# The dt projection of the SSD layer: packed weight layout, product matmuls and the transpose back to tokens

A Trainium2 kernel in Tile, reviewed for correctness before it was run.

## The reference

~~~python
import jax, jax.numpy as jnp
from jax import lax
import numpy as np
D_MODEL = 2048
BATCH = 1
SEQ = 256
DEPTH = 2
N_A_LAYERS = DEPTH // 2
N_B_LAYERS = DEPTH - N_A_LAYERS
SSD_EXPAND = 2
SSD_D_INNER = SSD_EXPAND * D_MODEL
SSD_HEAD_DIM = 64
SSD_N_HEADS = SSD_D_INNER // SSD_HEAD_DIM
SSD_N_GROUPS = 8
SSD_HEADS_PER_GROUP = SSD_N_HEADS // SSD_N_GROUPS
SSD_D_STATE = 128
SSD_CONV_W = 4
SSD_CHUNK = 256
SSD_BC_DIM = SSD_N_GROUPS * SSD_D_STATE
SSD_CONV_DIM = SSD_D_INNER + 2 * SSD_BC_DIM
SSD_IN_DIM = SSD_D_INNER + SSD_CONV_DIM + SSD_N_HEADS
DIL_PATTERNS = ((128, 1), (512, 4), (2048, 16))
DIL_N_GROUPS = len(DIL_PATTERNS)
DIL_HEADS = 8
DIL_HEAD_DIM = 128
DIL_Q_WIDTH = DIL_N_GROUPS * DIL_HEADS * DIL_HEAD_DIM
DIL_OUT_WIDTH = DIL_HEADS * DIL_HEAD_DIM
DIL_IN_DIM = DIL_Q_WIDTH + DIL_OUT_WIDTH
DIL_KV_DIM = 2 * DIL_Q_WIDTH
DIL_BLOCK = 128
DEEPNORM_ALPHA = (2 * DEPTH) ** 0.25
DEEPNORM_BETA = (8 * DEPTH) ** -0.25
LN_EPS = 1e-5
RMS_EPS = 1e-5
kernel_name = "hybrid_yoco_ssd_dilated_alibi_deepnorm"
def _layer_norm(x, g, b):
    xf = x.astype(jnp.float32)
    mu = jnp.mean(xf, -1, keepdims=True)
    var = jnp.mean(jnp.square(xf - mu), -1, keepdims=True)
    return ((xf - mu) * lax.rsqrt(var + LN_EPS)).astype(x.dtype) * g + b
def _adaln(c, w, b):
    mod = jax.nn.silu(c) @ w + b
    shift, scale, gate = jnp.split(mod, 3, axis=-1)
    return shift[:, None, :], scale[:, None, :], gate[:, None, :]
def _causal_depthwise_conv(x, w, b):
    y = lax.conv_general_dilated(
        x, w[:, None, :], window_strides=(1,), padding=[(SSD_CONV_W - 1, 0)],
        dimension_numbers=("NWC", "WIO", "NWC"), feature_group_count=x.shape[-1])
    return y + b
def _ssd_chunked(xdt, dtA, Bm, Cm):
    f32 = jnp.float32
    bsz, L = xdt.shape[:2]
    G, K, P, N = SSD_N_GROUPS, SSD_HEADS_PER_GROUP, SSD_HEAD_DIM, SSD_D_STATE
    Lp = -(-L // SSD_CHUNK) * SSD_CHUNK
    nc = Lp // SSD_CHUNK
    def chunks(a):
        a = jnp.pad(a, [(0, 0), (0, Lp - L)] + [(0, 0)] * (a.ndim - 2))
        a = a.reshape((bsz, nc, SSD_CHUNK) + a.shape[2:])
        return jnp.moveaxis(a, 1, 0)
    xs = chunks(xdt.reshape(bsz, L, G, K, P).astype(f32))
    As = chunks(dtA.reshape(bsz, L, G, K).astype(f32))
    Bs = chunks(Bm.astype(f32))
    Cs = chunks(Cm.astype(f32))
    causal = jnp.tril(jnp.ones((SSD_CHUNK, SSD_CHUNK), bool))[None, :, :, None, None]
    def step(state, inp):
        xc, ac, bc, cc = inp
        acum = jnp.cumsum(ac, axis=1)
        seg = acum[:, :, None] - acum[:, None, :]
        decay = jnp.exp(jnp.where(causal, seg, -jnp.inf))
        cb = jnp.einsum("blgn,bsgn->blsg", cc, bc)
        y_diag = jnp.einsum("blsgk,bsgkp->blgkp", cb[..., None] * decay, xc)
        y_off = jnp.einsum("blgn,bgkpn->blgkp", cc, state) * jnp.exp(acum)[..., None]
        tail = jnp.exp(acum[:, -1:] - acum)
        new_state = (state * jnp.exp(acum[:, -1])[..., None, None]
                     + jnp.einsum("bsgn,bsgkp->bgkpn", bc, xc * tail[..., None]))
        return new_state, y_diag + y_off
    state0 = jnp.zeros((bsz, G, K, P, N), f32)
    _, ys = lax.scan(step, state0, (xs, As, Bs, Cs))
    ys = jnp.moveaxis(ys, 0, 1).reshape(bsz, Lp, SSD_N_HEADS * P)
    return ys[:, :L]
def _ssd_mixer(h, in_w, conv_w, conv_b, dt_bias, A_log, D_skip, norm_g, out_w):
    bsz, L, _ = h.shape
    proj = h @ in_w
    z, xBC, dt = jnp.split(proj, [SSD_D_INNER, SSD_D_INNER + SSD_CONV_DIM], axis=-1)
    xBC = jax.nn.silu(_causal_depthwise_conv(xBC, conv_w, conv_b))
    xs, Bm, Cm = jnp.split(xBC, [SSD_D_INNER, SSD_D_INNER + SSD_BC_DIM], axis=-1)
    xs = xs.reshape(bsz, L, SSD_N_HEADS, SSD_HEAD_DIM)
    Bm = Bm.reshape(bsz, L, SSD_N_GROUPS, SSD_D_STATE)
    Cm = Cm.reshape(bsz, L, SSD_N_GROUPS, SSD_D_STATE)
    dt = jax.nn.softplus((dt + dt_bias).astype(jnp.float32))
    A = -jnp.exp(A_log.astype(jnp.float32))
    y = _ssd_chunked(xs * dt[..., None], dt * A, Bm, Cm)
    y = y + (xs * D_skip[:, None]).reshape(bsz, L, SSD_D_INNER)
    y = y * jax.nn.silu(z.astype(jnp.float32))
    yg = y.reshape(bsz, L, SSD_N_GROUPS, -1)
    yg = yg * lax.rsqrt(jnp.mean(jnp.square(yg), -1, keepdims=True) + RMS_EPS)
    y = yg.reshape(bsz, L, SSD_D_INNER).astype(h.dtype) * norm_g
    return y @ out_w
def _alibi_slopes():
    n = DIL_N_GROUPS * DIL_HEADS
    s = 2.0 ** (-8.0 * np.arange(1, n + 1) / n)
    return jnp.asarray(s.reshape(DIL_N_GROUPS, DIL_HEADS), dtype=jnp.float32)
def _dilated_window_attention(q, k, v, window, dilation, slopes):
    f32 = jnp.float32
    bsz, L, H, E = q.shape
    span = window // dilation
    M = -(-L // (dilation * DIL_BLOCK)) * DIL_BLOCK
    nb = M // DIL_BLOCK
    pad = M * dilation - L
    def to_blocks(a):
        a = jnp.pad(a, [(0, 0), (0, pad), (0, 0), (0, 0)])
        a = a.reshape(bsz, M, dilation, H, E).transpose(0, 2, 1, 3, 4)
        return a.reshape(bsz, dilation, nb, DIL_BLOCK, H, E)
    def with_prev(a):
        prev = jnp.pad(a[:, :, :-1], [(0, 0), (0, 0), (1, 0), (0, 0), (0, 0), (0, 0)])
        return jnp.concatenate([prev, a], axis=3)
    qb = to_blocks(q)
    kb = with_prev(to_blocks(k))
    vb = with_prev(to_blocks(v))
    s = jnp.einsum("brnqhe,brnkhe->brnhqk", qb, kb,
                   preferred_element_type=f32) * (E ** -0.5)
    qi = jnp.arange(DIL_BLOCK)[:, None]
    kj = jnp.arange(2 * DIL_BLOCK)[None, :]
    delta = qi + DIL_BLOCK - kj
    valid = (delta >= 0) & (delta <= span)
    first = (jnp.arange(nb) == 0)[:, None, None]
    valid = valid[None] & ~(first & (kj < DIL_BLOCK)[None])
    alibi = -slopes[:, None, None] * (delta * dilation).astype(f32)[None]
    s = jnp.where(valid[None, None, :, None], s + alibi[None, None, None], -jnp.inf)
    m = jnp.max(s, -1, keepdims=True)
    p = jnp.exp(s - m)
    den = jnp.sum(p, -1)
    o = jnp.einsum("brnhqk,brnkhe->brnqhe", p, vb.astype(f32))
    o = o / jnp.moveaxis(den, 3, 4)[..., None]
    lse = jnp.moveaxis(m[..., 0] + jnp.log(den), 3, 4)
    def from_blocks(a):
        a = a.reshape((bsz, dilation, M) + a.shape[4:])
        a = jnp.moveaxis(a, 1, 2).reshape((bsz, M * dilation) + a.shape[3:])
        return a[:, :L]
    return from_blocks(o), from_blocks(lse)
def _shared_kv(x, kv_w):
    bsz, L, _ = x.shape
    k, v = jnp.split(x @ kv_w, 2, axis=-1)
    shp = (bsz, L, DIL_N_GROUPS, DIL_HEADS, DIL_HEAD_DIM)
    return k.reshape(shp), v.reshape(shp)
def _dilated_mixer(h, k_sh, v_sh, in_w, out_w):
    bsz, L, _ = h.shape
    q, z = jnp.split(h @ in_w, [DIL_Q_WIDTH], axis=-1)
    q = q.reshape(bsz, L, DIL_N_GROUPS, DIL_HEADS, DIL_HEAD_DIM)
    slopes = _alibi_slopes()
    outs, lses = [], []
    for g, (window, dilation) in enumerate(DIL_PATTERNS):
        o, lse = _dilated_window_attention(q[:, :, g], k_sh[:, :, g], v_sh[:, :, g],
                                           window, dilation, slopes[g])
        outs.append(o)
        lses.append(lse)
    o = jnp.stack(outs, 2)
    wts = jax.nn.softmax(jnp.stack(lses, 2), axis=2)
    o = jnp.einsum("blghe,blgh->blhe", o, wts).reshape(bsz, L, DIL_OUT_WIDTH)
    o = o.astype(h.dtype) * jax.nn.silu(z)
    return o @ out_w
def setup_inputs(seed: int = 0) -> dict:
    key = jax.random.key(seed)
    ks = jax.random.split(key, 20)
    f32 = jnp.float32
    nA, nB, D = N_A_LAYERS, N_B_LAYERS, D_MODEL
    nrm = lambda k, shp, sc: jax.random.normal(k, shp, f32) * sc
    dt0 = jnp.exp(jax.random.uniform(ks[8], (nA, SSD_N_HEADS), f32,
                                     np.log(1e-3), np.log(1e-1)))
    return {
        "x": nrm(ks[0], (BATCH, SEQ, D), 1.0),
        "c": nrm(ks[1], (BATCH, D), 1.0),
        "ada_w": nrm(ks[2], (DEPTH, D, 3 * D), 0.1 * D ** -0.5),
        "ada_b": nrm(ks[3], (DEPTH, 3 * D), 0.01),
        "ln_g": 1.0 + nrm(ks[4], (DEPTH, D), 0.01),
        "ln_b": nrm(ks[5], (DEPTH, D), 0.01),
        "a_in_w": nrm(ks[6], (nA, D, SSD_IN_DIM), D ** -0.5),
        "a_conv_w": nrm(ks[7], (nA, SSD_CONV_W, SSD_CONV_DIM), SSD_CONV_W ** -0.5),
        "a_conv_b": nrm(ks[9], (nA, SSD_CONV_DIM), 0.01),
        "a_dt_bias": dt0 + jnp.log(-jnp.expm1(-dt0)),
        "a_A_log": jnp.log(jax.random.uniform(ks[10], (nA, SSD_N_HEADS), f32, 1.0, 16.0)),
        "a_D": 1.0 + nrm(ks[11], (nA, SSD_N_HEADS), 0.01),
        "a_norm_g": 1.0 + nrm(ks[12], (nA, SSD_D_INNER), 0.01),
        "a_out_w": nrm(ks[13], (nA, SSD_D_INNER, D), DEEPNORM_BETA * SSD_D_INNER ** -0.5),
        "kv_w": nrm(ks[14], (D, DIL_KV_DIM), D ** -0.5),
        "b_in_w": nrm(ks[15], (nB, D, DIL_IN_DIM), D ** -0.5),
        "b_out_w": nrm(ks[16], (nB, DIL_OUT_WIDTH, D), DEEPNORM_BETA * DIL_OUT_WIDTH ** -0.5),
    }
def reference(x, c, ada_w, ada_b, ln_g, ln_b, a_in_w, a_conv_w, a_conv_b, a_dt_bias,
              a_A_log, a_D, a_norm_g, a_out_w, kv_w, b_in_w, b_out_w):
    k_sh, v_sh = None, None
    for layer in range(DEPTH):
        shift, scale, gate = _adaln(c, ada_w[layer], ada_b[layer])
        h = x * (1.0 + scale) + shift
        if layer < N_A_LAYERS:
            i = layer
            y = _ssd_mixer(h, a_in_w[i], a_conv_w[i], a_conv_b[i], a_dt_bias[i],
                           a_A_log[i], a_D[i], a_norm_g[i], a_out_w[i])
        else:
            i = layer - N_A_LAYERS
            y = _dilated_mixer(h, k_sh, v_sh, b_in_w[i], b_out_w[i])
        x = _layer_norm(DEEPNORM_ALPHA * x + (1.0 + gate) * y, ln_g[layer], ln_b[layer])
        if layer == N_A_LAYERS - 1:
            k_sh, v_sh = _shared_kv(x, kv_w)
    return x
_drawn_inputs = setup_inputs
def setup_inputs(seed=0):
    import zlib
    import numpy as np
    out = dict(_drawn_inputs(seed))
    spreads = {}
    factors = {'ada_b': 6.572, 'ln_g': 4.032, 'ln_b': 3.886, 'a_conv_b': 8.0, 'a_D': 8.0, 'a_norm_g': 8.0}
    for name, (base, spread) in spreads.items():
        noise = np.random.default_rng([zlib.crc32(name.encode()), seed]).standard_normal(out[name].shape)
        drawn = base * np.exp(spread * noise) if base else spread * noise
        out[name] = __import__('jax').numpy.asarray(drawn.astype(out[name].dtype))
    for name, factor in factors.items():
        out[name] = (out[name] * factor).astype(out[name].dtype)
    return out
~~~

## The kernel before

This version passed the check below.

Parts that the change does not touch are left out, as marked.

~~~python
import heapq
import random
from contextlib import ExitStack
import numpy as np
import concourse.bass as bass
import concourse.tile as tile
from concourse import mybir
from concourse._compat import with_exitstack
F32 = mybir.dt.float32
F32R = mybir.dt.float32r
I32 = mybir.dt.int32
AF = mybir.ActivationFunctionType
ALU = mybir.AluOpType
AX = mybir.AxisListType
PSUM = bass.MemoryType.PSUM
DRAM = bass.MemoryType.DRAM
P = 128
L = 256
D = 2048
KT = D // P
DI = 4096
G = 8
HPG = 8
NH = 64
H = 8
NG = 3
ALPHA = 4.0 ** 0.25
EPS = 1e-5
SCALE = 128.0 ** -0.5
NEG = -1.0e30
SLOPES = [2.0 ** (-8.0 * n / 24.0) for n in range(1, 25)]
_SIZES = [("adab", 2 * 3 * 16), ("convw", 48 * 4), ("convb", 48), ("normg", 32),
# ... lines 33 to 37 left out
NPAR = _o
CI, CC, CT, CM, NCONST = 0, 128, 144, 272, 528
NKEY = 768
WSUB = [("xs", g) for g in range(1, G)] + [("bc", g) for g in (2, 4, 6)]
CD, CA, NBIAS = 0, NKEY, 2 * NKEY
PINS = []
@with_exitstack
def trunk(ctx, tc, xT, x, ada0, par, cst, bias, lnrow, ada, wdt, win, wsub, wout, wkv, wk, wbin, wbout, out):
    nc = tc.nc
    del PINS[:]
    V, S, T = nc.vector, nc.scalar, nc.tensor
    cons = ctx.enter_context(tc.tile_pool(name="cons", bufs=1))
    wp = ctx.enter_context(tc.tile_pool(name="wp", bufs=3))
    act = ctx.enter_context(tc.tile_pool(name="act", bufs=1))
    sm = ctx.enter_context(tc.tile_pool(name="sm", bufs=2))
    dr = ctx.enter_context(tc.tile_pool(name="dr", bufs=2, space=DRAM))
    mm = ctx.enter_context(tc.tile_pool(name="mm", bufs=4, space=PSUM))
# ... lines 55 to 58 left out
    cb_ = cons.tile([P, D], F32, name="cb_")
    NB = OFF["adab"][1]
    adab_ = cons.tile([P, NB], F32, name="adab")
    prm = cons.tile([P, NPAR - NB], F32, name="prm")
    cc = cons.tile([P, NCONST], F32, name="cc")
    cons.tile([P, 16], F32, name="pad")
    def pv(name):
        a, b = OFF[name]
        return prm[:, a - NB:b - NB]
# ... lines 68 to 70 left out
    ones = cons.tile([P, P], F32, name="ones")
# ... lines 72 to 77 left out
    def load_piece(src, n=1):
        raw = wp.tile([P, 1024], F32, name="raw", bufs=6)
# ... lines 80 to 83 left out
    def split(raw, into=None, n=1):
        hi, lo = into or [wp.tile([P, 1024], F32R, name=n_, bufs=4) for n_ in ("whi", "wlo")]
# ... lines 86 to 102 left out
    state, recent = [0], [None]
    def cm_piece(src, q, ps, ahi, alo, k0=0, k1=KT, raw=None, n=1):
        hi, lo = split(load_piece(src[q]) if raw is None else raw, n=n)
        for k in range(2):
# ... lines 107 to 116 left out
    def acc_pair(pool=None):
        return [(pool or mm).tile([P, 2, L], F32, name="acc") for _ in range(2)]
    def cm_part(part, ps, w, k, kt, both, high, first):
        hi, lo = w
        for n in range(2):
# ... lines 122 to 124 left out
            else:
                T.matmul(ps[n][:, 0, :], lo[:, k, c_], high[:, kt, :], start=first, stop=False, skip_group_check=True)
    def split4(raw):
        return [t.rearrange("p k n -> p (k n)").rearrange("p (k n) -> p k n", k=4) for t in split(raw)]
    def sides(i):
# ... lines 130 to 160 left out
    def tiles(ps):
        return [ps[n // 2][:, n % 2, :] for n in range(4)]
    def tm_piece(src, q, ps, ahi, alo, k0=0, k1=KT, raw=None):
        tm_mults(q, split(load_piece(src[q]) if raw is None else raw), ps, ahi, alo, k0, k1, range(2))
    def tm_mults(q, w, ps, ahi, alo, k0, k1, blocks):
# ... lines 166 to 174 left out
    def tm_pair():
        return [mm.tile([P, 512], F32, name="acc") for _ in range(2)]
    def tm_chunk(src, ahi, alo, nk=KT, rate=(0, 1), k0=0, pre=None, split_end=0):
        ps = tm_pair()
        n = nk // 2 - split_end
# ... lines 180 to 192 left out
    sm.tile([P, 24], F32, name="pad", bufs=1)
    magic = cons.tile([P, 2], I32, name="magic")
    V.memset(magic, 0x5F3759DF)
    def rsqrt(v, tag):
        y = sm.tile(list(v.shape), F32, name=tag + "y")
        sh = sm.tile(list(v.shape), I32, name=tag + "s")
        V.tensor_scalar(sh, v.bitcast(I32), 1, None, op0=ALU.logical_shift_right)
        V.tensor_tensor(y.bitcast(I32), magic[:, :v.shape[1]], sh, op=ALU.subtract)
        t = sm.tile(list(v.shape), F32, name=tag + "t")
# ... lines 202 to 206 left out
    KIND = ("shift", "scale", "gate")
    mod = [cons.tile([P, KT, 3], F32, name=f"mod{i}") for i in range(2)]
    gated = [dr.tile([D], F32, name=f"gated{i}", bufs=1) for i in range(2)]
# ... lines 210 to 214 left out
    def ada_load(pool, layer, kind, ct):
        raw = pool.tile([P, D], F32, name="araw", bufs=2)
        n = ada_parts(layer, kind, ct)
        for c_ in [slice(0, 1536)] if n == 3 else parts(1536, n) if n == 2 else parts(D, 1):
            m = nc.sync.dma_start(raw[:, c_], ada[layer, KIND.index(kind), ct][:, c_])
            note((kind, ct, layer), m)
        return raw
    def ada_parts(layer, kind, ct):
        return {0: 3, 1: 2}.get(ct, 1) if layer == 0 and kind != "gate" else 1
    def ada_dot(layer, kind, ct, raw, first=None):
        j = KIND.index(kind)
        to = mod[layer][:, ct, j:j + 1]
        n = ada_parts(layer, kind, ct)
        if n == 1:
            V.scalar_tensor_tensor(raw, raw, 1.0, cb_, op0=ALU.mult, op1=ALU.mult, accum_out=to)
            return
        sums = ada_sums(ct, n)
        for i, c_ in enumerate(parts(1536, n)):
            note(("dot", ct), V.scalar_tensor_tensor(raw[:, c_], raw[:, c_], 1.0, cb_[:, c_], op0=ALU.mult,
                                                     op1=ALU.mult, accum_out=sums[:, j, i:i + 1]))
        if kind == "shift":
            V.tensor_copy(sums[:, :, n + 1], adab[:, 0, ct, 0:2])
            S.activation(sums[:, :, n], first[1][ct][:, 0, 0:2], AF.Copy)
            note(("dot", ct), V.tensor_reduce(mod[0][:, ct, 0:2], sums, axis=AX.X, op=ALU.add))
    def ada_sums(ct, n):
# ... lines 240 to 243 left out
    def gate_out(layer):
        ada_bias(layer, slice(0, KT), slice(2, 3))
        pt = aux.tile([P, 512], F32, name="aux")[:KT, :P]
        T.transpose(pt, mod[layer][:, :, 2], ident)
        row = sm.tile([KT, P], F32, name="row", bufs=1)
        V.tensor_copy(row, pt)
        nc.sync.dma_start(gated[layer].rearrange("(k p) -> k p", p=P), row)
    def queue(pool, cols):
        loaded = [ada_load(pool, *cols[0])]
        def step(i):
            raw = loaded.pop(0)
            if i + 1 < len(cols):
                loaded.append(ada_load(pool, *cols[i + 1]))
            ada_dot(*cols[i], raw)
        jobs.extend(lambda i=i: step(i) for i in range(len(cols)))
    def drain():
        while jobs:
            jobs.pop(0)()
    hp = act.tile([P, KT, 2, L], F32R, name="actT")
    hhi, hlo = hp[:, :, 0, :], hp[:, :, 1, :]
    with ExitStack() as cA:
        pa = cA.enter_context(tc.tile_pool(name="pa", bufs=1))
        y = [pa.tile([P, 2, 512], F32, name=f"y{g}") for g in range(G)]
        def as_cm(t):
            return t.rearrange("p b n -> p (b n)").rearrange("p (i l) -> p i l", i=4)
        dtT = pa.tile([P, 2, NH], F32, name="dtT")
        vv = pa.tile([P, 128], F32, name="vv")
        cumT = pa.tile([P, 2, NH], F32, name="cumT")
        dec = pa.tile([P, 2, NH], F32, name="dec")
        cumd = dr.tile([64, L], F32, name="cumd", bufs=1)
        with ExitStack() as cS:
            wp1 = cS.enter_context(tc.tile_pool(name="wp1", bufs=2))
            p0 = cS.enter_context(tc.tile_pool(name="p0", bufs=2))
            szt = [p0.tile([P, 2, 512], F32, name="sz") for _ in range(2)]
# ... lines 278 to 282 left out
            def conv(ps, ct, dst):
                w = pv("convw")[:, 4 * ct:4 * ct + 4]
                acc = p0.tile([P, L], F32, name="cacc", bufs=3)
                S.activation(acc, ps, AF.Identity, bias=pv("convb")[:, ct:ct + 1], scale=w[:, 3:4])
                for j in (2, 1, 0):
                    o = 3 - j
                    V.scalar_tensor_tensor(acc[:, o:], ps[:, :L - o], w[:, j:j + 1], acc[:, o:],
                                           op0=ALU.mult, op1=ALU.add)
                S.activation(dst, acc, AF.Silu)
            def bc_conv(g, t):
                for i in range(2):
                    bc[g + i] = p0.tile([P, 2, L], F32, name="bcm", bufs=3)
                    conv(t[2 * i], 32 + g + i, bc[g + i][:, 0, :])
                    conv(t[2 * i + 1], 40 + g + i, bc[g + i][:, 1, :])
            def xs_conv(g, t):
                xs[g] = p0.tile([P, 4, L], F32, name="xs")
                for i in range(4):
                    conv(t[i], 4 * g + i, xs[g][:, i, :])
            def hh_(kt):
                return hhi[:, kt, :]
            def hl_(kt):
                return hlo[:, kt, :]
            def product(kind, g, pre=None):
                src, k0, part = begun.get((kind, g), (None, 0, None))
                if src is None:
                    src = win[{"bc": g // 2, "xs": 4 + g, "z": 12 + g}[kind]]
                if kind == "z":
                    ps = tm_chunk(src, hh_, hl_, rate=R, k0=k0, pre=pre)
                    if g not in sz:
                        sz[g] = p0.tile([P, 2, 512], F32, name="sz")
# ... lines 313 to 318 left out
                for w in range(2):
                    ps = cm_wide(wsub[2 * WSUB.index((kind, g)) + w], hp, hhi, rate=R, k0=k0)
                    for n in range(2):
                        if part is None:
                            t.append(p0.tile([P, L], F32, name="ct", bufs=4))
                            S.activation(t[-1], ps[n][:, 1, :], AF.Copy)
                            V.tensor_tensor(t[-1], ps[n][:, 0, :], t[-1], op=ALU.add)
                        else:
# ... lines 327 to 333 left out
            with ExitStack() as c0:
                pe = c0.enter_context(tc.tile_pool(name="pe", bufs=2))
                ex = c0.enter_context(tc.tile_pool(name="ex", bufs=4, space=PSUM))
                first = [acc_pair(ex), acc_pair(ex)]
                cols = [(0, kind, kt) for kt in range(KT) for kind in ("scale", "shift")]
                raws, xts, late = [], {}, []
                def fetch():
                    i = len(raws)
                    if i < len(cols):
                        raws.append(ada_load((wp1, pe)[i // 2 % 2], *cols[i]))
                def fetch_x(kt):
                    xts[kt // 2] = pe.tile([P, 2, L], F32, name="xt")
                    note("x", nc.sync.dma_start(xts[kt // 2], xT[:, kt:kt + 2, :]))
                def h_step():
                    _, kind, kt = cols[h_step.i]
                    raw = raws[h_step.i]
                    h_step.i += 1
                    if kind == "scale" and kt % 2 == 0 and kt:
                        fetch_x(kt)
                    ada_dot(0, kind, kt, raw, first)
                    fetch()
                    while late:
                        late.pop()()
                    if kind == "shift":
                        if ada_parts(0, kind, kt) == 1:
                            ada_bias(0, slice(kt, kt + 1), slice(0, 2))
                        t = pe.tile([P, L], F32, name="htmp")
                        S.activation(t, xts[kt // 2][:, kt % 2, :], AF.Identity, bias=shift(0, kt), scale=scale(0, kt))
                        S.activation(hhi[:, kt, :], t, AF.Copy)
                        late.append(lambda: note("hlo", V.tensor_tensor(hlo[:, kt, :], t, hhi[:, kt, :].bitcast(F32),
                                                                        op=ALU.subtract)))
                h_step.i = 0
                names = "z0 z1 x1 b2 z2 b4 z4 b6 z6 z5".split()
                part = {n: p[1:] for n, p in zip(names, begun.values())}
                two = "h"
                order = []
                for row in ("b4:0. b6:0. h h z1:0. z2:0. b2:0 x1:0", "b2:1. x1:1. z1:1. z4:0 z4:1 h h",
                            "z4:2. z0:0 z0:1 z0:2. z5:0 h h", "z5:1 z5:2 z5:3. z6:0 z6:1 h h",
                            "z6:2 z6:3 z6:4. b4:1 b4:2 h h", "b4:3 b4:4 b4:5. b6:1 b6:2 h h",
                            "b6:3 b6:4 b6:5. z2:1 z2:2 h h", "h h z2:3 z2:4 z2:5 z2:6."):
                    for w in row.split():
                        if w == two:
                            n = -2 if sum(o[0] == -2 for o in order) == sum(o[0] == -1 for o in order) else -1
                            order.append((n, sum(o[0] == n for o in order), False))
                        else:
                            order.append((w[:2], int(w[3]), w[-1] == "."))
                order[-5:-5] = [("dt", 0, False), ("dt", 1, False)]
                source = {"dt": wdt, -2: win[0], -1: win[4], **{n: p[0] for n, p in zip(names, begun.values())}}
                pss = {-2: first[0], -1: first[1]}
                pieces = []
                def fetch_piece():
                    if len(pieces) < len(order):
                        k, q, _ = order[len(pieces)]
                        pieces.append(load_piece(source[k][q], 2 if len(pieces) < 4 else 1))
                cw = [t.rearrange("p b n -> p (b n)") for t in szt]
                note("first", nc.sync.dma_start(cc[:, :CT], cst[:, :CT]))
                fetch()
                note("first", nc.sync.dma_start(cw[0], ada0[0]))
                fetch()
                cs = cc[:, CC:CT]
                S.activation(cs, cs, AF.Silu)
                stir(first[1][1][:, 0, :P], 4)
                def spread(i):
                    pc = mm.tile([P, 512], F32, name="acc")
                    for k in range(4):
                        m = T.matmul(pc[:, k * P:k * P + P], cs[:, 4 * i + k:4 * i + k + 1].to_broadcast([P, P]), ident,
                                     start=True, stop=True)
                    S.activation(cb_[:, 512 * i:512 * i + 512], pc, AF.Copy)
                    return m
                for i in range(3):
# ... lines 404 to 412 left out
                fetch_x(0)
                note("first", nc.sync.dma_start(adab_, par[:, :NB]))
                V.tensor_scalar(adab[:, :, :, 1:3], adab[:, :, :, 1:3], 1.0, None, op0=ALU.add)
                note("first", nc.sync.dma_start(cw[1], ada0[1]))
                list(last_dots(1))
                fetch_piece()
                fetch_piece()
                fetch()
                fetch_piece()
                for _ in range(2):
                    for _ in range(2):
                        h_step()
                    while late:
                        late.pop()()
                    fetch_piece()
                def dt_piece(q, raw):
                    if q == 0:
                        pss["dt"] = mm.tile([P, 2, L], F32, name="acc")[:, 0, :]
                    pd = pss["dt"]
                    hi, lo = (t.rearrange("p k n -> p (k n)").rearrange("p (k n) -> p k n", n=P) for t in split(raw))
                    for k in range(8):
                        kt = 8 * q + k
                        T.matmul(pd, hi[:, k, :], hhi[:, kt, :], start=kt == 0, stop=False)
                        T.matmul(pd, hi[:, k, :], hlo[:, kt, :], start=False, stop=False)
                        T.matmul(pd, lo[:, k, :], hhi[:, kt, :], start=False, stop=kt == KT - 1)
                    if q == 0:
                        return
                    row = pe.tile([64, L], F32, name="dtrow", bufs=1)
                    S.activation(row, pd[:64], AF.Identity, bias=pv("dtb")[:64])
                    pt = mm.tile([P, 2, L], F32, name="acc")[:, 0, :128]
                    for b in range(2):
                        T.transpose(pt[:, 64 * b:64 * b + 64], row[:, b * P:b * P + P], ident[:64, :64])
                    V.tensor_copy(vv, pt)
                begin, done = {}, set()
                for i, (k, q, ends) in enumerate(order):
                    fetch_piece()
                    if i == 16:
                        note("later", nc.sync.dma_start(prm, par[:, NB:]))
                    if i == 20:
                        note("later", nc.sync.dma_start(cc[:, CT:], cst[:, CT:]))
                    if k == "dt":
                        dt_piece(q, pieces[i])
                        continue
                    z = str(k)[0] == "z"
                    if k in part and k not in begin:
                        begin[k] = 2 * q
                        pss[k] = tm_pair() if z else acc_pair()
                    k0, k1 = (begin[k], 2 * q + 2 if ends else KT) if k in part else (0, KT)
                    if z:
                        tm_piece(source[k], q, pss[k], hh_, hl_, k0=k0, k1=k1, raw=pieces[i])
                    else:
                        cm_piece(source[k], q, pss[k], hhi, hlo, k0=k0, k1=k1, raw=pieces[i], n=2 if i < 4 else 1)
                    if ends:
                        del begin[k]
                        for w in range(2):
                            place = part[k][1][:, w, :] if z else part[k][1][:, 2 * w:2 * w + 2, :]
                            if k in done:
                                V.tensor_tensor(place, pss[k][w], place, op=ALU.add)
                            else:
                                S.activation(place, pss[k][w], AF.Copy)
                        done.add(k)
                    while h_step.i < min(len(cols), 4 + (i + 1) * 4 // 7):
# ... lines 475 to 482 left out
                PINS.extend((b, a, 0) for a, b in zip(loads, loads[1:]))
                line = noted[("dot", 0)] + low[0:4:2] + noted["hlo"][:1] + low[4:5] + dots[:2] + low[6:7] + dots[2:] + \
                    low[1:4:2] + noted["hlo"][1:2] + low[5::2]
                PINS.extend(zip(line[1:], line))
                PINS.extend((m, noted["hlo"][4], 0) for m in noted["later"])
                bc_conv(0, tiles(first[0]))
                xs_conv(0, tiles(first[1]))
            aux = cS.enter_context(tc.tile_pool(name="aux", bufs=2, space=PSUM, reuse_waits="tile"))
            aux2 = cS.enter_context(tc.tile_pool(name="aux2", bufs=2, space=PSUM, reuse_waits="tile"))
            px = pe = cS.enter_context(tc.tile_pool(name="px", bufs=2, reuse_waits="tile"))
            R = (1, 5)
            scratch = wp1.tile([P, D], F32, name="araw")
# ... lines 495 to 507 left out
            V.scalar_tensor_tensor(dtT.rearrange("p b h -> p (b h)"), vv, 0.0, q_, op0=ALU.max, op1=ALU.add)
            S.activation(ea, pv("alog"), AF.Exp)
            V.scalar_tensor_tensor(aT, dtT, -1.0, ea[:, None, :].to_broadcast([P, 2, NH]), op0=ALU.mult, op1=ALU.mult)
            pc = aux.tile([P, 512], F32, name="aux")[:, :192].rearrange("p (b h) -> p b h", b=3)
            T.matmul(pc[:, 0:2, :], tri, aT, start=True, stop=True)
            T.matmul(pc[:, 2, :], ones, aT[:, 0, :], start=True, stop=True)
            V.tensor_copy(cumT, pc[:, 0:2, :])
            V.tensor_tensor(dec[:, 0, :], pc[:, 2, :], cumT[:, 0, :], op=ALU.subtract)
            S.activation(dec[:, 0, :], dec[:, 0, :], AF.Exp)
            S.activation(dec[:, 1, :], cumT[:, 1, :], AF.Exp)
            V.tensor_tensor(dec[:, 0, :], dec[:, 0, :], dtT[:, 0, :], op=ALU.mult)
            pr = aux.tile([P, 512], F32, name="aux")[:64, :L]
            for b in range(2):
                T.transpose(pr[:, b * P:b * P + P], cumT[:, b, :], ident)
            V.tensor_copy(cumr, pr)
            nc.sync.dma_start(cumd, cumr)
            def stage1(g):
                pcb = aux.tile([P, 512], F32, name="aux")[:, :384].rearrange("p (a n) -> p a n", a=3)
                bm, cm_ = bc[g][:, 0, :], bc[g][:, 1, :]
                T.matmul(pcb[:, 0:3:2, :], bm[:, 0:P], cm_, start=True, stop=True)
                T.matmul(pcb[:, 1, :], bm[:, P:L], cm_[:, P:L], start=True, stop=True)
                cb = px.tile([P, 3, P], F32, name="cb")
                V.tensor_tensor(cb[:, 0:2, :], pcb[:, 0:2, :], cbmask.rearrange("p (a n) -> p a n", a=2), op=ALU.mult)
                S.activation(cb[:, 2, :], pcb[:, 2, :], AF.Copy)
                segs = []
                for w in range(2):
                    h0 = g * HPG + 4 * w
                    cbc = px.tile([P, 4, 2, P], F32, name="cbc")
                    nc.sync.dma_start(cbc, bass.AP(tensor=cumd.tensor, offset=cumd.offset + h0 * L,
                                                   ap=[[0, P], [L, 4], [P, 2], [1, P]]))
                    seg = px.tile([P, 4, 2, P], F32, name="seg")
                    for hh in range(4):
                        for b in range(2):
                            S.activation(seg[:, hh, b, :], cbc[:, hh, b, :], AF.Relu,
                                         bias=cumT[:, b, h0 + hh:h0 + hh + 1], scale=-1.0)
                    S.activation(seg, seg, AF.Exp, scale=-1.0)
                    V.tensor_tensor(seg.rearrange("p h b n -> p h (b n)"), seg.rearrange("p h b n -> p h (b n)"),
# ... lines 545 to 547 left out
                xd = px.tile([P, 2, 512], F32, name="xd", bufs=1)
                for b in range(2):
                    px_ = aux.tile([P, 512], F32, name="aux")
                    for i in range(4):
                        T.transpose(px_[:, i * P:i * P + P], xs[g][:, i, b * P:b * P + P], ident)
                    heads = px_.rearrange("p (h e) -> p h e", h=HPG)
                    V.tensor_tensor(xd[:, b, :].rearrange("p (h e) -> p h e", h=HPG), heads,
# ... lines 555 to 559 left out
                    if b == 0:
                        xo = px.tile([P, 512], F32, name="xo", bufs=1)
# ... lines 562 to 564 left out
                return segs, xd, cb, xo
            dskip = pv("dsk")
            def stage2(g, segs, xd, cb, xo):
                ss = sm.tile([P, 2], F32, name="ss")
                po = aux.tile([P, 512], F32, name="aux")
                T.matmul(po, cb[:, 2, :], xo, start=True, stop=True)
                V.tensor_tensor(xo.rearrange("p (h e) -> p h e", h=HPG), po.rearrange("p (h e) -> p h e", h=HPG),
                                dec[:, 1, g * HPG:(g + 1) * HPG, None].to_broadcast([P, HPG, 64]), op=ALU.mult)
                V.tensor_tensor(y[g][:, 1, :], xo, y[g][:, 1, :], op=ALU.add)
                for b in range(2):
                    py = aux2.tile([P, 512], F32, name="py")
                    for hh in range(HPG):
                        e_ = slice(64 * hh, 64 * hh + 64)
                        T.matmul(py[:, e_], segs[hh // 4][:, hh % 4, b, :], xd[:, b, e_], start=True, stop=True)
                    V.tensor_tensor(y[g][:, b, :], py, y[g][:, b, :], op=ALU.add)
                    V.tensor_tensor(y[g][:, b, :], y[g][:, b, :], sz[g][:, b, :], op=ALU.mult)
                    S.activation(py, y[g][:, b, :], AF.Square, accum_out=ss[:, b:b + 1])
                ms = sm.tile([P, 2], F32, name="ms")
                V.tensor_scalar(ms, ss, 1.0 / 512, EPS, op0=ALU.mult, op1=ALU.add)
                return rsqrt(ms, "a")
            def stage3(g, rs):
                for b in range(2):
                    S.activation(y[g][:, b, :], y[g][:, b, :], AF.Copy, scale=rs[:, b:b + 1])
            product("z", 0)
            rs = None
            for g in range(G - 1):
                if g == 1:
                    queue(wp1, [(0, "gate", kt) for kt in range(KT)])
                    jobs.append(lambda: gate_out(0))
                if g % 2 == 1:
# ... lines 595 to 610 left out
        aux = ctx.enter_context(tc.tile_pool(name="auxb", bufs=2, space=PSUM, reuse_waits="tile"))
        pn = cA.enter_context(tc.tile_pool(name="pn", bufs=1, reuse_waits="tile"))
        yp = act.tile([P, 2, KT, L], F32R, name="actT")
        yhi = [yp[:, 0], yp[:, 1]]
        ylo = {g: pn.tile([P, 4, L], F32R, name=f"ylo{g}") for g in (0, 1, 2, 3, 4, 7, 5, 6)}
        def y_tiles(g):
            for j in range(0, 4, 2):
                pt = aux.tile([P, 512], F32, name="aux").rearrange("p (i l) -> p i l", i=2)
                for i in range(2):
                    for b in range(2):
                        T.transpose(pt[:, i, b * P:b * P + P], y[g][:, b, (j + i) * P:(j + i) * P + P], ident)
                for i in range(2):
                    ct = 4 * g + j + i
# ... lines 624 to 632 left out
        pu = ctx.enter_context(tc.tile_pool(name="pu", bufs=1, side="right"))
        u = [pu.tile([P, D], F32, name=f"u{b}") for b in range(2)]
        st = [sm.tile([P, 4, 6], F32, name=f"st{b}", bufs=1) for b in range(2)]
# ... lines 636 to 641 left out
        root = sm.tile([P, 1], F32, name="root", bufs=1)
        def root_ahead(n, b):
            S.activation(root, st[b][:, n, 0:1], AF.Sqrt, scale=0.0)
        def ln_scale(blocks=(0, 1), stats=None, shift_too=True):
            n, tag = len(blocks), "m%d%d" % (blocks[0], blocks[-1])
            mv = sm.tile([P, n, 2], F32, name=tag + "mv", bufs=1)
            for i, b in enumerate(blocks):
                V.bn_aggr(mv[:, i, :], stats or st[b])
            hv, sd, t, r, nb = (sm.tile([P, n], F32, name=tag + x, bufs=1) for x in ("hv", "sd", "t", "r", "nb"))
# ... lines 651 to 665 left out
        for n in range(4):
# ... lines 667 to 671 left out
            gt = pn.tile([P, 512], F32, name="gt")
            bcast(gt, gated[0], 512 * n)
            for b in range(2):
                xr = pn.tile([P, 512], F32, name="xr", bufs=2)
# ... lines 676 to 681 left out
        stir(aux.tile([P, 512], F32, name="aux")[:, :P], 20, recent[0])
# ... lines 683 to 691 left out
    xp = act.tile([P, KT, 2, L], F32R, name="actT")
    xhi, xlo = xp[:, :, 0, :], xp[:, :, 1, :]
    pb = ctx.enter_context(tc.tile_pool(name="pb", bufs=1))
    hx, lx = (lambda kt: xhi[:, kt, :]), (lambda kt: xlo[:, kt, :])
    def x_tiles(q):
        for kt in (2 * q, 2 * q + 1):
            pt = aux.tile([P, 512], F32, name="aux")[:, :L]
# ... lines 699 to 701 left out
            t = pl.tile([P, L], F32, name="xtmp")
# ... lines 703 to 709 left out
    kk = [pb.tile([P, 12, L], F32, name=f"kk{i}").rearrange("p (g i) l -> p g i l", g=NG) for i in range(2)]
    vt = [pb.tile([P, NG, 2, 512], F32, name=f"vt{i}") for i in range(2)]
    with ExitStack() as cL:
        pl = cL.enter_context(tc.tile_pool(name="pl", bufs=3))
        ex = cL.enter_context(tc.tile_pool(name="ex1", bufs=2, space=PSUM))
# ... lines 715 to 720 left out
        R = (2, 5)
# ... lines 722 to 732 left out
        for kt in range(KT):
            t = pl.tile([P, L], F32, name="htmp")
# ... lines 735 to 737 left out
        for n in range(4):
            cs_ = slice(512 * n, 512 * n + 512)
            lnr = [pl.tile([P, 512], F32, name=f"lnr{i}", bufs=2) for i in range(2)]
# ... lines 741 to 746 left out
    pc2 = cQ.enter_context(tc.tile_pool(name="pc2", bufs=2))
    aux2 = ctx.enter_context(tc.tile_pool(name="aux3", bufs=2, space=PSUM))
# ... lines 749 to 751 left out
    R = (0, 1)
    def queries(hq):
        qq = pc2.tile([P, 12, L], F32, name="qq").rearrange("p (g i) l -> p g i l", g=NG)
# ... lines 755 to 758 left out
    def attend(hq, qq):
        for i in range(4):
            h = 4 * hq + i
            bi = pc2.tile([P, NKEY], F32, name="bi", bufs=2)
# ... lines 763 to 765 left out
            pT = pc2.tile([P, 2, 4, P], F32, name="pT", bufs=1)
            for b in range(2):
                cb = slice(b * P, b * P + P)
                pq = aux.tile([P, 512], F32, name="aux")
# ... lines 770 to 772 left out
                sc = pc2.tile([P, 512], F32, name=f"sc{b}", bufs=1)
                V.scalar_tensor_tensor(sc.rearrange("p (a k) -> p a k", a=2), pq.rearrange("p (a k) -> p a k", a=2), SCALE,
                                       bi[:, 0:b + 2:b + 1], op0=ALU.mult, op1=ALU.add)
                nm = sm.tile([P, 1], F32, name="nm")
                V.tensor_reduce(nm, sc, axis=AX.X, op=ALU.max, negate=True)
                den = sm.tile([P, 1], F32, name="den")
# ... lines 779 to 781 left out
                pp = aux2.tile([P, 512], F32, name="po")
# ... lines 783 to 788 left out
            po = aux2.tile([P, 512], F32, name="po")[:, :L]
# ... lines 790 to 808 left out
    oghi = pb.tile([P, H, L], F32R, name="kk0")
    oglo = pb.tile([P, H, L], F32R, name="vt0")
# ... lines 811 to 815 left out
    gl = act.tile([P, 2, 2, D], F32, name="actT")
# ... lines 817 to 821 left out
    pf = ctx.enter_context(tc.tile_pool(name="pf", bufs=1, reuse_waits="tile"))
    og = (lambda kt: oghi[:, kt, :]), (lambda kt: oglo[:, kt, :])
    st8 = sm.tile([P, 8, 6], F32, name="st8", bufs=1)
# ... lines 825 to 833 left out
    spare = {"hi": pb.tile([P, 3, 1024], F32R, name="kk1"), "lo": pb.tile([P, 3, 1024], F32R, name="vt1")}
    held = []
    for i in range(8):
        into = [spare[h][:, i, :] if i < 3 else pf.tile([P, 1024], F32R, name=f"{h}{i}") for h in ("hi", "lo")] \
            if i < 7 else None
        held.append(split(load_piece(wbout[2 + i // 4][i % 4]), into=into))
    diag = pf.tile([P, 2, P], F32, name="diag")
# ... lines 841 to 855 left out
    for i in range(2):
        w, c = slice(256 * i, 256 * i + 256), slice(1536 + 256 * i, 1792 + 256 * i)
        half = (mm.tile([P, 512], F32, name="acc") if i else ps[1][1])[:, :256]
# ... lines 859 to 862 left out
    po = [(aux if c % 2 else aux2).tile([P, 512], F32, name="aux" if c % 2 else "po") for c in range(3)]
# ... lines 864 to 984 left out
RATE, DMALAT, LANES = 425e3, 2.0, 8
ROUNDS = 30
LOOK = 3
# ... lines 988 to 1060 left out
def forward(P, key, hold, penalty=1.3):
# ... lines 1062 to 1261 left out
    if bad:
        raise Exception("stuck: %d %s" % (len(bad), [(nodes[i].e, i, nodes[i].allocs) for i in bad[:5]]))
    return start, fin, order, slotedge, who
def backward(P, start, fin, order, slotedge, T):
    nodes, tiles, bytag, ordinal, rng = P
    n = len(nodes)
# ... lines 1268 to 1286 left out
    last = None
    for i in order:
        if nodes[i].e == "PE":
            if last is not None:
# ... lines 1291 to 1319 left out
    for i in first:
        go(i)
    while True:
        best, be = None, None
        for e in engines:
# ... lines 1325 to 1343 left out
def arrange(tc, rounds=ROUNDS):
    ins = list(tc.nc.cur_bb.bb.instructions)
    work = [x for x in ins if type(x).__name__ != "BassTilePoolBoundary"]
    P = prepare(ins, tc.info.pools, PINS)
    key, best, near = [float(v.i) for v in P[0]], None, random.Random(0)
    for k in range(rounds):
        start, fin, order, slotedge, _ = forward(P, key, 3.0 if k else 0.0)
        due = backward(P, start, fin, order, slotedge, max(fin))[0]
        if best is None or max(fin) < best[0]:
            best = max(fin), order, due
        key = due if k < 8 else [d + near.gauss(0, 0.2) for d in best[2]]
    last = {}
    for i in best[1]:
        e = P[0][i].e
        if e in last:
            tc.add_manual_dep(work[i], last[e].name, mybir.DependencyInfo(
                mybir.DependencyClass.NoSync, mybir.DependencyReason.DATA), reason="order")
        last[e] = work[i]
def _cm(v):
    return v.reshape(-1, P).T
def _pieces(w, ncol=512, k=2):
    K_, N_ = w.shape
    a = w.reshape(K_ // (P * k), k, P, N_ // ncol, ncol)
    return np.ascontiguousarray(a.transpose(3, 0, 2, 1, 4)).reshape(N_ // ncol, K_ // (P * k), P, k * ncol)
def _dt(w):
    a = np.zeros((2, 8, P, P), w.dtype)
    a[..., :64] = w.reshape(2, 8, P, 64)
    return a.transpose(0, 2, 1, 3).reshape(2, P, 1024)
def _layout(x, c, ada_w, ada_b, ln_g, ln_b, a_in_w, a_conv_w, a_conv_b, a_dt_bias,
            a_A_log, a_D, a_norm_g, a_out_w, kv_w, b_in_w, b_out_w):
    f = np.float32
    par = np.zeros((P, NPAR), f)
    def put(name, a):
        par[:a.shape[0], OFF[name][0]:OFF[name][1]] = a
    ab = ada_b.reshape(2, 3, KT, P)
    put("adab", ab.transpose(3, 0, 2, 1).reshape(P, 96))
    put("convw", a_conv_w[0].T.reshape(48, P, 4).transpose(1, 0, 2).reshape(P, 192))
    put("convb", _cm(a_conv_b[0]))
    put("normg", _cm(a_norm_g[0]))
    put("dsk", np.broadcast_to(a_D[0], (P, 64)))
    put("dtb", a_dt_bias[0][:, None])
    put("alog", np.broadcast_to(a_A_log[0], (P, 64)))
    put("lng", _cm(ln_g[0]))
    put("lnb", _cm(ln_b[0]))
    cst = np.zeros((P, NCONST), f)
    i = np.arange(P)
    cst[:, CI:CI + 128] = np.eye(P)
    cst[:, CC:CT] = _cm(c.reshape(-1))
    up = (i[:, None] <= i[None, :]).astype(f)
    cst[:, CT:CT + 128] = up
    cst[:, CM:CM + 256] = np.concatenate([up, up], 1)
    bias = np.zeros((P, NBIAS), f)
    at = np.arange(L).reshape(64, 4).T.reshape(-1)
    delta = at[:, None] - at[None, :]
    near = delta[:P, :P]
    delta = np.concatenate([near, near, delta[:P], delta[P:]], 1)
    win_, dil = (np.repeat(a, (P, P, 2 * L))[None, :] for a in ((512, 2048, 128), (4, 16, 1)))
    bias[:, CD:CD + NKEY] = -delta
    bias[:, CA:CA + NKEY] = np.where((delta >= 0) & (delta % dil == 0) & (delta <= win_), 0.0, NEG)
    ada = ada_w.reshape(2, D, 3, KT, P).transpose(0, 2, 3, 4, 1)
    ada0 = ada_w.reshape(2, KT, P, 3, KT, P)[0, 12:, :, :2, :2].transpose(3, 1, 0, 2, 4).reshape(2, P, 1024)
    w = a_in_w[0]
    z, xs, bb, cc, dt = (w[:, a:b] for a, b in ((0, 4096), (4096, 8192), (8192, 9216), (9216, 10240), (10240, 10304)))
    bc = np.stack([bb.reshape(D, G, P), cc.reshape(D, G, P)], 2).reshape(D, 2048)
    win = _pieces(np.concatenate([bc, xs, z], 1))
    return {
        "xT": x[0].T.reshape(KT, P, L).transpose(1, 0, 2), "x": x[0], "ada0": ada0, "par": par, "cst": cst, "bias": bias,
        "lnrow": np.stack([ln_g[0], ln_b[0], ln_g[1], ln_b[1]]),
        "ada": ada, "wdt": _dt(dt), "win": win,
        "wsub": _pieces(np.concatenate([xs[:, 512:], bc[:, 512:]], 1), 256, 4),
        "wout": _pieces(a_out_w[0]), "wkv": _pieces(kv_w[:, 3072:]), "wbin": _pieces(b_in_w[0], 256, 4),
        "wk": _pieces(kv_w[:, :3072].reshape(D, 3, 2, 512).transpose(0, 2, 1, 3).reshape(D, 3072), 256, 4), "wbout": _pieces(b_out_w[0]),
    }
def kernel(**inputs):
# ... lines 1418 to 1420 left out
    from concourse.bass_utils import run_bass_kernel_spmd as _run
    laid = _layout(**{k: np.asarray(v) for k, v in inputs.items()})
    nc = _bacc.Bacc("TRN2", target_bir_lowering=False, num_devices=1)
    arrays, args = {}, {}
    for name, a in laid.items():
        a = np.ascontiguousarray(a)
        arrays[f"in_{name}"] = a
        args[name] = nc.dram_tensor(f"in_{name}", a.shape, _mybir.dt.from_np(a.dtype), kind="ExternalInput").ap()
    out = nc.dram_tensor("out", (L, D), _mybir.dt.float32, kind="ExternalOutput").ap()
# ... lines 1430 to 1432 left out
    r = _run(nc, [arrays], core_ids=[0])
    return np.asarray(r.results[0]["out"]).reshape(1, L, D)
~~~

## The change

The dt weights have only 64 columns, so the old code padded them to 128 with zeros and ran three matmuls per k-tile. The new code loads the weights unpadded in one piece and puts the high part in stationary columns 0–63 and the low part in columns 64–127. One 512-column matmul per k-tile then takes both halves of the activations. The three wanted partial products are summed by accumulating identity matmuls that also do the transpose.

~~~diff
--- before.py
+++ after.py
@@ -376,9 +376,9 @@
                             n = -2 if sum(o[0] == -2 for o in order) == sum(o[0] == -1 for o in order) else -1
                             order.append((n, sum(o[0] == n for o in order), False))
                         else:
                             order.append((w[:2], int(w[3]), w[-1] == "."))
-                order[-5:-5] = [("dt", 0, False), ("dt", 1, False)]
+                order[-5:-5] = [("dt", 0, False)]
                 source = {"dt": wdt, -2: win[0], -1: win[4], **{n: p[0] for n, p in zip(names, begun.values())}}
                 pss = {-2: first[0], -1: first[1]}
                 pieces = []
                 def fetch_piece():
@@ -424,25 +424,27 @@
                         h_step()
                     while late:
                         late.pop()()
                     fetch_piece()
-                def dt_piece(q, raw):
-                    if q == 0:
-                        pss["dt"] = mm.tile([P, 2, L], F32, name="acc")[:, 0, :]
-                    pd = pss["dt"]
-                    hi, lo = (t.rearrange("p k n -> p (k n)").rearrange("p (k n) -> p k n", n=P) for t in split(raw))
-                    for k in range(8):
-                        kt = 8 * q + k
-                        T.matmul(pd, hi[:, k, :], hhi[:, kt, :], start=kt == 0, stop=False)
-                        T.matmul(pd, hi[:, k, :], hlo[:, kt, :], start=False, stop=False)
-                        T.matmul(pd, lo[:, k, :], hhi[:, kt, :], start=False, stop=kt == KT - 1)
-                    if q == 0:
-                        return
-                    row = pe.tile([64, L], F32, name="dtrow", bufs=1)
-                    S.activation(row, pd[:64], AF.Identity, bias=pv("dtb")[:64])
+                def dt_product(raw):
+                    raw = raw.rearrange("p (k n) -> p k n", n=NH)
+                    pd = mm.tile([P, 2, L], F32, name="acc")
+                    w = [wp.tile([P, 1024], F32R, name=n_, bufs=4).rearrange("p (k j n) -> p k j n", j=2, n=NH) for n_ in ("whi", "wlo")]
+                    for i in range(2):
+                        hi, r = w[i][:, :, 0, :], raw[:, 8 * i:8 * i + 8, :]
+                        S.activation(hi, r, AF.Copy)
+                        V.tensor_tensor(w[i][:, :, 1, :], r, hi.bitcast(F32), op=ALU.subtract)
+                    for kt in range(KT):
+                        T.matmul(pd, w[kt // 8][:, kt % 8], hp[:, kt], start=kt == 0, stop=kt == KT - 1)
+                    row = pe.tile([P, 2, L], F32, name="dtrow", bufs=1)
+                    S.activation(row[:, 0], pd[:, 0], AF.Identity, bias=pv("dtb"))
+                    S.activation(row[:NH, 1], pd[:NH, 1], AF.Copy)
                     pt = mm.tile([P, 2, L], F32, name="acc")[:, 0, :128]
                     for b in range(2):
-                        T.transpose(pt[:, 64 * b:64 * b + 64], row[:, b * P:b * P + P], ident[:64, :64])
+                        c_, o = slice(b * P, b * P + P), pt[:, NH * b:NH * b + NH]
+                        T.matmul(o, row[:NH, 0, c_], ident[:NH, :NH], start=True, stop=False)
+                        T.matmul(o, row[NH:, 0, c_], ident[NH:, NH:], start=False, stop=False)
+                        T.matmul(o, row[:NH, 1, c_], ident[:NH, :NH], start=False, stop=True)
                     V.tensor_copy(vv, pt)
                 begin, done = {}, set()
                 for i, (k, q, ends) in enumerate(order):
                     fetch_piece()
@@ -450,9 +452,9 @@
                         note("later", nc.sync.dma_start(prm, par[:, NB:]))
                     if i == 20:
                         note("later", nc.sync.dma_start(cc[:, CT:], cst[:, CT:]))
                     if k == "dt":
-                        dt_piece(q, pieces[i])
+                        dt_product(pieces[i])
                         continue
                     z = str(k)[0] == "z"
                     if k in part and k not in begin:
                         begin[k] = 2 * q
@@ -1365,11 +1367,9 @@
     K_, N_ = w.shape
     a = w.reshape(K_ // (P * k), k, P, N_ // ncol, ncol)
     return np.ascontiguousarray(a.transpose(3, 0, 2, 1, 4)).reshape(N_ // ncol, K_ // (P * k), P, k * ncol)
 def _dt(w):
-    a = np.zeros((2, 8, P, P), w.dtype)
-    a[..., :64] = w.reshape(2, 8, P, 64)
-    return a.transpose(0, 2, 1, 3).reshape(2, P, 1024)
+    return w.reshape(1, KT, P, NH).transpose(0, 2, 1, 3).reshape(1, P, KT * NH)
 def _layout(x, c, ada_w, ada_b, ln_g, ln_b, a_in_w, a_conv_w, a_conv_b, a_dt_bias,
             a_A_log, a_D, a_norm_g, a_out_w, kv_w, b_in_w, b_out_w):
     f = np.float32
     par = np.zeros((P, NPAR), f)
~~~

## The check

The check is the build for the chip, then a run in the instruction-level simulator with its race detector on. The run must end, and the outputs must be finite and agree with the reference within bounds. The ways it can end:

A. it passes
B. a data race: two accesses to the same memory (SBUF, PSUM or DRAM) that nothing orders, a PSUM bank conflict among them
C. a semaphore race: a wait that different increments can meet, or an increment or clear that is not ordered with a wait and can change what the wait sees
D. deadlock or hang: instructions wait on each other for ever, whether the build finds the cycle, the simulator stops, or the run times out
E. NaN or inf turns up in an output or on the way
F. wrong values: finite, but they differ from the reference by more than the check allows
G. a read of memory that was never written or still holds another tile's data, or an access out of bounds
H. the build refuses the kernel: no space, an operand or instruction that the hardware rules do not allow, or a check of the builder such as low-precision accumulation
I. the chip stops the program with an error

## The review, before the run

**Row-group change inside one PSUM group (least trusted).** The transposes became `T.matmul(o, row[:NH, 0, c_], ident[:NH, :NH], start=True, stop=False)`, then the same with `row[NH:, 0, c_]` and `ident[NH:, NH:]`, then `row[:NH, 1, c_]`.
- Each contracts 64 rows. The second sits on partitions 64–127 for both operands, so its tile position is (64, 0), which is legal. `ident[NH:, NH:]` is a true 64×64 identity.
- All three write the same bank and all four quadrants. The Trainium skill's PSUM page warns that writes from different row tiles into one bank and quadrant can collide on silicon.
- In the simulator they are in-order instructions of one engine on one tile. A detector that models concurrent row tiles would object here.

**Written bits.** For b=0, start clears the bank and the next two matmuls accumulate over the same 64 columns. For b=1, start clears the bank's bits again, but group 0 is already complete and its data stays. Same-bank accesses within a tile are serialised, so the scheduler cannot interleave the two groups. All 128 columns of `pt` are written before `V.tensor_copy(vv, pt)`.

**Product.** `pd` is [128, 2, 256] fp32, 2 KiB, exactly one bank.
- The moving operand `hp[:, kt]` is [P, 2, L], high then low.
- The stationary `w[kt // 8][:, kt % 8]` is [P, 2, 64], contiguous, 128 columns.
- `pd[:64, 0]` is hi·hhi, `pd[64:, 0]` is lo·hhi and `pd[:64, 1]` is hi·hlo. These are the three old terms. lo·hlo in `pd[64:, 1]` is never read.
- A two-dimensional free pattern on the stationary side has no visible precedent here, a small build risk.

**Bias.** `bias=pv("dtb")` now covers 128 partitions. `par` starts as `np.zeros` and `put` fills only 64 rows, so the low half gets 0 and the bias is added once.

**Layout.** `w.reshape(1, KT, P, NH).transpose(0, 2, 1, 3)` gives [1, 128, 16·64]. `raw.rearrange("p (k n) -> p k n", n=NH)` gives 16 k-tiles. Slices `8 * i:8 * i + 8` match `w[kt // 8]` and `kt % 8`. `source["dt"][0]` is valid and nothing asks for index 1.

**Readiness of `hp`.** The order has 56 entries without dt, so the single dt lands at index 51. Steps of h reach 32 when (i+1)·4//7 ≥ 28, at i=48. Entry 50 is the last bc piece and already reads high and low of k-tile 15, so moving all of dt to 51 reads nothing new. `prm` is loaded at i=16.

**Slots.** `mm` has four banks: two for open `z2`, one for `pd`, one for `pt`, the same peak as before. One `whi` and one `wlo` are taken instead of two each. One fewer `raw` load is queued. No new wait cycle appears.

**SBUF.** `dtrow` grows from 1 to 2 KiB per partition. The visible `pe` tiles total 16+4+2+2 = 24 KiB. The later `px` pool, over the same base, shows 3+8+8+4+2 = 25 KiB, so the increase should fit.

**Uninitialised reads.** `row[NH:, 1]` is never written, and no matmul reads it.

**Dtypes.** Both parts are written through F32R outputs, as in `split`. The final sum runs in fp32 against an identity.

**Pins.** The low-part pins appear to concern the first four pieces, which are split in two halves. dt comes much later and no visible pin names it.

Chances: A 0.73, B 0.08, C 0.01, D 0.04, E 0.01, F 0.03, G 0.02, H 0.06, I 0.02.

Forecast: A

## The result

The version failed with a data race.

~~~text
PsumBankConflict: PSUM bank conflict (core 0): PE WRITE(acc_1777) and the earlier PE WRITE(acc_1777) both use PSUM bank 3, partitions 0-31, and nothing orders them: the earlier instruction is PE instruction #1051 and engine PE is only synchronized with PE instructions through #1042. PSUM collision: two Tensor Engine matmuls from different row tiles (stationary operands at SBUF partitions 0 and 64, tiling mode 64x128) write the same PSUM bank quadrant (partitions 0-127 and 0-127) without ordering. The PE array runs different row tiles of one tiling mode concurrently; on trn2 this is NRT error 1004 (PSUM_COLLISION) at 4 or more fp32 columns per matmul and silently wrong sums at 1-2 columns. Order the two with a semaphore wait, or put them on different banks. (neuron-cc's scheduler fences such pairs, in a pass concourse does not run; Tile serializes the accesses to each PSUM bank.)
Prior Instruction I-1778 :  PE Matmult wait:S[Activation_49]>=122 out=[dt.float32@acc_1777_set:[[512, 128], [1, 64]]] in=[dt.float32@cc_75_set:[[528, 64], [1, 64]], dt.float32@dtrow_1774_set:[[512, 64], [1, 128]]] start_tensor_calc=True stop_tensor_calc=False tile_size=(64, 128) tile_position=(0, 0) 
Current Instruction I-1779 :  PE Matmult out=[dt.float32@acc_1777_set:[[512, 128], [1, 64]]] in=[dt.float32@cc_75_set+33856:[[528, 64], [1, 64]], dt.float32@dtrow_1774_set+32768:[[512, 64], [1, 128]]] start_tensor_calc=False stop_tensor_calc=False tile_size=(64, 128) tile_position=(64, 0) 
~~~

## The repair

A later version passed the same check. Against the failing version:

~~~diff
--- before.py
+++ after.py
@@ -429,27 +429,26 @@
                     raw = raw.rearrange("p (k n) -> p k n", n=NH)
                     pd = mm.tile([P, 2, L], F32, name="acc")
                     w = [wp.tile([P, 1024], F32R, name=n_, bufs=4).rearrange("p (k j n) -> p k j n", j=2, n=NH) for n_ in ("whi", "wlo")]
                     for i in range(2):
                         hi, r = w[i][:, :, 0, :], raw[:, 8 * i:8 * i + 8, :]
                         S.activation(hi, r, AF.Copy)
                         V.tensor_tensor(w[i][:, :, 1, :], r, hi.bitcast(F32), op=ALU.subtract)
                     for kt in range(KT):
                         T.matmul(pd, w[kt // 8][:, kt % 8], hp[:, kt], start=kt == 0, stop=kt == KT - 1)
-                    row = pe.tile([P, 2, L], F32, name="dtrow", bufs=1)
-                    S.activation(row[:, 0], pd[:, 0], AF.Identity, bias=pv("dtb"))
-                    S.activation(row[:NH, 1], pd[:NH, 1], AF.Copy)
+                    row = pe.tile([P, L + NH], F32, name="dtrow", bufs=1)
+                    pairs = row[:, L:]
+                    V.tensor_tensor(pairs, ident[:, :NH], ident[:, NH:], op=ALU.add)
+                    S.activation(row[:, :L], pd[:, 0], AF.Identity, bias=pv("dtb"))
+                    V.tensor_tensor(row[:NH, :L], pd[:NH, 1], row[:NH, :L], op=ALU.add)
                     pt = mm.tile([P, 2, L], F32, name="acc")[:, 0, :128]
                     for b in range(2):
-                        c_, o = slice(b * P, b * P + P), pt[:, NH * b:NH * b + NH]
-                        T.matmul(o, row[:NH, 0, c_], ident[:NH, :NH], start=True, stop=False)
-                        T.matmul(o, row[NH:, 0, c_], ident[NH:, NH:], start=False, stop=False)
-                        T.matmul(o, row[:NH, 1, c_], ident[:NH, :NH], start=False, stop=True)
+                        T.matmul(pt[:, NH * b:NH * b + NH], row[:, b * P:b * P + P], pairs, start=True, stop=True)
                     V.tensor_copy(vv, pt)
                 begin, done = {}, set()
                 for i, (k, q, ends) in enumerate(order):
                     fetch_piece()
                     if i == 16:
                         note("later", nc.sync.dma_start(prm, par[:, NB:]))
                     if i == 20:
                         note("later", nc.sync.dma_start(cc[:, CT:], cst[:, CT:]))
                     if k == "dt":
~~~

## Why

**The fault.** It lies in the token-transposing step of `dt_product`. For each b, three matmuls accumulate into the same `o`:

- `T.matmul(o, row[:NH, 0, c_], ident[:NH, :NH], start=True, stop=False)`
- `T.matmul(o, row[NH:, 0, c_], ident[NH:, NH:], start=False, stop=False)`
- `T.matmul(o, row[:NH, 1, c_], ident[:NH, :NH], start=False, stop=True)`

With NH = 64, each contracts 64 partitions. The first and third have operands on partitions 0–63, the second on partitions 64–127. The start partition of the operands picks the row tile, so the group runs on row tile 0, then 64, then 0. `o` keeps its bank and all 128 partitions throughout.

**The message.** It matches the first two matmuls of the b = 0 trip.

- I-1778 has `start_tensor_calc=True` and `tile_position=(0, 0)`. It reads `dtrow` at offset 0, which is `row[:NH, 0, 0:128]`.
- I-1779 has `tile_position=(64, 0)`. Its `dtrow` offset is 32768 = 64·512, which is partition 64, plane 0, column 0. Its `cc` offset is 33856 = 64·528 + 64, which is `ident[64:, 64:]`.
- Both outputs have the same base and pattern.

I-1779 prints no wait. PE is synchronized with its own instructions only through #1042, and the earlier write is #1051. Program order is therefore the only thing between the two writes. The checker does not accept it, because different row tiles of one tiling mode run concurrently.

By the same reading, matmuls two and three conflict as well, and so do the pairs of the b = 1 trip. The run stopped at the first pair, so these are not run.

The previous version was free of this. Both its transposes read `row[:, b * P:b * P + P]` of a 64-partition tile with `ident[:64, :64]`, so both used row tile 0.

**The repair.** The removing line is the single `T.matmul(pt[:, NH * b:NH * b + NH], row[:, b * P:b * P + P], pairs, start=True, stop=True)`. It contracts all 128 partitions, so no row-tile split remains and the two trips use the same full-height position.

`pairs` makes this correct. `ident[:, :NH]` is the identity over zeros and `ident[:, NH:]` is zeros over the identity, so their sum is two stacked 64×64 identities. The matmul then gives `row[m] + row[64 + m]` per token, which adds the lo·hhi term to the hi·hhi one.

The third term, hi·hlo, is added beforehand by `V.tensor_tensor(row[:NH, :L], pd[:NH, 1], row[:NH, :L], op=ALU.add)`. This takes the third matmul out of the bank.

This cures the fault: the concurrent pair no longer exists. The diff adds no explicit wait and silences no check.

**What has nothing to do with it.** The new `_dt` layout, the single dt entry in `order`, the `whi`/`wlo` packing and the 16 product matmuls into `pd` are unchanged in the passing version. The tile shape `[P, L + NH]` follows from dropping the second plane and storing `pairs`. The bias is still applied once over 128 rows.

**Not settled.**
- The message says that accesses to each PSUM bank are serialized by the framework, yet this pair had no wait. `arrange` chains each engine with `NoSync` edges, which fix order without a wait. Whether they played a part is not shown.
- Separate banks, or a semaphore wait between the matmuls, are the message's own suggestions and are not run.
- Keeping the third term as a 64-row matmul beside the 128-row one is not run.

## On a chip

It can be expected to do harm on a chip. The Trainium skill's page "PSUM — Partial Sum Buffer" reports trn2 measurements of two TensorE writes from different row tiles of one tiling mode into one bank and quadrant: error 1004 at 4 or more fp32 columns, and each matmul here writes 64. This kernel itself was not run on a chip.

## The review in hindsight

The review named the cause as its least trusted place and even said that "A detector that models concurrent row tiles would object here", yet it chose A and gave B 0.08.

The wrong step is "In the simulator they are in-order instructions of one engine on one tile." The sentence is true, but the review took issue order on PE as enough to keep the two writes apart. It also wrote "Same-bank accesses within a tile are serialised" without asking whether that means a wait between two PE instructions. The check was stated to run with a race detector and to count a PSUM bank conflict as a data race, so a hazard documented for silicon deserved most of the weight.

The code was enough to find the conflicting pair, though not to prove that no wait would be inserted between its two matmuls. `row[:NH, 0, c_]` and `row[NH:, 0, c_]` start at partitions 0 and 64, both contract 64 rows, and both write the same `o` with nothing between them. "Legal" tile position was checked, but concurrent execution was not followed to its end. The replaced transposes kept both operands at partition 0, so this change was what brought a second row tile into the bank.

The closings on layout, bias and readiness of `hp` agree with the repaired version, which kept the layout and product lines and the 128-row bias and passed. The closing on unwritten rows holds by the code; the repaired version has no second plane in `row` to test it.

## What to carry to other kernels

When a change makes matmuls contract fewer than 128 partitions, list the start partition of each one's operands and the bank and quadrants of its output. Where partial sums lie on both partition halves, one 128-row matmul against stacked identities adds them without splitting the rows.
